# A change to a kernel

A Trainium2 kernel in raw Bass. Each change is traced through the code before it is run; then its result is given, and at the end why.

## The inputs

From the reference program:

~~~python
D_MODEL = 2048
BATCH = 1
SEQ = 512
DEPTH = 1
GDN_HEADS = 8
GDN_DK = 128
GDN_DV = 128
GDN_CONV = 4
GDN_CHUNK = 64
GDN_KEY_W = GDN_HEADS * GDN_DK
GDN_VAL_W = GDN_HEADS * GDN_DV
GDN_QKV_W = 2 * GDN_KEY_W + GDN_VAL_W
MLA_HEADS = 8
MLA_Q_RANK = 512
MLA_KV_RANK = 256
MLA_NOPE = 128
MLA_ROPE = 64
MLA_V = 128
MLA_QK = MLA_NOPE + MLA_ROPE
MLA_VAL_W = MLA_HEADS * MLA_V
ROPE_THETA = 10000.0
Q_BLOCK = 128
NORM_EPS = 1e-6
POS_OFFSET_MAX = 1024
IN_WIDTHS = (
    GDN_QKV_W,
    GDN_VAL_W,
    GDN_HEADS,
    GDN_HEADS,
    MLA_Q_RANK,
    MLA_KV_RANK,
    MLA_ROPE,
    MLA_VAL_W,
    D_MODEL,
    D_MODEL,
)
D_IN = GDN_QKV_W + GDN_VAL_W + 2 * GDN_HEADS + MLA_Q_RANK + MLA_KV_RANK + MLA_ROPE + MLA_VAL_W + 2 * D_MODEL
kernel_name = "gated_deltanet_mla_parallel_hybrid"
_drawn_inputs = setup_inputs
def setup_inputs(seed: int = 0) -> dict:
    key = jax.random.key(seed)
    ks = jax.random.split(key, 18)
    f32 = jnp.float32
    x = jax.random.normal(ks[0], (BATCH, SEQ, D_MODEL), f32)
    offsets = jax.random.randint(ks[1], (BATCH, 1), 0, POS_OFFSET_MAX, dtype=jnp.int32)
    positions = (offsets + jnp.arange(SEQ, dtype=jnp.int32)[None, :]).astype(jnp.int32)
    norm_w = 1.0 + 0.02 * jax.random.normal(ks[2], (DEPTH, D_MODEL), f32)
    w_in = jax.random.normal(ks[3], (DEPTH, D_MODEL, D_IN), f32) * D_MODEL ** -0.5
    conv_w = jax.random.normal(ks[4], (DEPTH, GDN_CONV, GDN_QKV_W), f32) * GDN_CONV ** -0.5
    a_log = jnp.log(jax.random.uniform(ks[5], (DEPTH, GDN_HEADS), f32, 1.0, 16.0))
    dt = jnp.exp(jax.random.uniform(ks[6], (DEPTH, GDN_HEADS), f32, math.log(1e-3), math.log(1e-1)))
    dt_bias = dt + jnp.log(-jnp.expm1(-dt))
    gdn_norm_w = 1.0 + 0.02 * jax.random.normal(ks[7], (DEPTH, GDN_DV), f32)
    q_norm_w = 1.0 + 0.02 * jax.random.normal(ks[8], (DEPTH, MLA_Q_RANK), f32)
    w_uq = jax.random.normal(ks[9], (DEPTH, MLA_Q_RANK, MLA_HEADS * MLA_QK), f32) * MLA_Q_RANK ** -0.5
    kv_norm_w = 1.0 + 0.02 * jax.random.normal(ks[10], (DEPTH, MLA_KV_RANK), f32)
    w_ukv = jax.random.normal(ks[11], (DEPTH, MLA_KV_RANK, MLA_HEADS * (MLA_NOPE + MLA_V)), f32) * MLA_KV_RANK ** -0.5
    proj_a = jax.random.normal(ks[12], (DEPTH, GDN_VAL_W, D_MODEL), f32) * GDN_VAL_W ** -0.5
    proj_b = jax.random.normal(ks[13], (DEPTH, MLA_VAL_W, D_MODEL), f32) * MLA_VAL_W ** -0.5
    w_out = jax.random.normal(ks[14], (DEPTH, D_MODEL, D_MODEL), f32) * D_MODEL ** -0.5
    final_norm_w = 1.0 + 0.02 * jax.random.normal(ks[15], (D_MODEL,), f32)
    return {"x": x, "positions": positions, "norm_w": norm_w, "w_in": w_in, "conv_w": conv_w,
            "a_log": a_log, "dt_bias": dt_bias, "gdn_norm_w": gdn_norm_w, "q_norm_w": q_norm_w,
            "w_uq": w_uq, "kv_norm_w": kv_norm_w, "w_ukv": w_ukv, "proj_a": proj_a,
            "proj_b": proj_b, "w_out": w_out, "final_norm_w": final_norm_w}
def setup_inputs(seed=0):
    import zlib
    import numpy as np
    out = dict(_drawn_inputs(seed))
    spreads = {}
    factors = {'norm_w': 5.218,
     'gdn_norm_w': 8.0,
     'q_norm_w': 8.0,
     'kv_norm_w': 8.0,
     'final_norm_w': 2.746}
    for name, (base, spread) in spreads.items():
        noise = np.random.default_rng([zlib.crc32(name.encode()), seed]).standard_normal(out[name].shape)
        drawn = base * np.exp(spread * noise) if base else spread * noise
        out[name] = __import__('jax').numpy.asarray(drawn.astype(out[name].dtype))
    for name, factor in factors.items():
        out[name] = (out[name] * factor).astype(out[name].dtype)
    return out
~~~

## The kernel

This version passes the check below. Parts that the changes do not touch are left out, as marked.

~~~python
import math
from contextlib import ExitStack
import numpy as np
import concourse.bass as bass
from concourse import mybir
P = 128
D_MODEL, SEQ = 2048, 512
KT = D_MODEL // P
NH = 8
Q_RANK, KV_RANK, ROPE = 512, 256, 64
CQ, CK = Q_RANK // P, KV_RANK // P
NCH = SEQ // P
EPS = 1e-6
SCALE = 1.0 / math.sqrt(128 + ROPE)
TILE = 2048
QT = TILE // 4
T_PRE = 0
N_PRE = CQ + CK + 1
T_QK = T_PRE + N_PRE
# ... lines 20 to 27 left out
AX_X = mybir.AxisListType.X
C_IDENT, C_SWAP, C_FOLD, C_ONES, C_MASKQ, C_MASKG = (n * P for n in range(6))
C_FREQ, C_TURN, C_TURN2PI, C_EPS = (6 * P + n for n in range(4))
N_CONST = 6 * P + 4
P_NORM, P_QN, P_KVN, P_GN = 0, KT, KT + CQ, KT + CQ + CK
P_CONV = P_GN + 1
P_DT = P_CONV + 24 * 4
# ... lines 35 to 40 stand in the diff
    def at(self, i, n):
        return i * self.per_turn + (self.base + n)
def program(nc, xt, x, positions, params, wfinal, stream, consts, masks, out):
    qk_dram = nc.dram_tensor("qk_scratch", [2 * NH, P, SEQ], F32, kind="Internal").ap()
    gb_dram = nc.dram_tensor("gb_scratch", [2 * NH, SEQ], F32, kind="Internal").ap()
    gate_dram = nc.dram_tensor("gate_scratch", [2 * KT, P, SEQ], F32, kind="Internal").ap()
    base_dram = nc.dram_tensor("base_scratch", [64, 16], F32, kind="Internal").ap()
    o_dram = nc.dram_tensor("o_scratch", [2 * NH, P, SEQ], F32, kind="Internal").ap()
    ctx = ExitStack()
    with ctx:
        base = (nc.sbuf_base + 63) // 64 * 64
        at = [base]
        def place(name, shape, dt, size=4, offset=None):
            n = int(np.prod(shape[1:])) * size
            if offset is None:
                offset = at[0]
                at[0] += (n + 63) // 64 * 64
            return nc.alloc_sbuf_tensor_at(name, shape, dt, offset=offset)
        w_raw = [place(f"w_raw{b}", [P, TILE], F32) for b in range(2)]
        w_hi = [place(f"w_hi{b}", [P, TILE], F32R) for b in range(2)]
        w_lo = [place(f"w_lo{b}", [P, TILE], F32R) for b in range(2)]
        const = place("const", [P, N_CONST], F32)
        param = place("param", [P, N_PARAM], F32)
        lmask = place("lmask", [P, 7, P], U8, 1)
# ... lines 65 to 68 left out
        h_hi = place("h_hi", [P, KT, SEQ], F32R)
        h_lo = place("h_lo", [P, KT, SEQ], F32R)
# ... lines 71 to 74 left out
        slots = place("slots", [P, n_slots, SEQ], F32)
        assert n_slots >= 31, n_slots
        m_hi = place("m_hi", [P, KT, SEQ], F32R, offset=c_off)
        m_lo = place("m_lo", [P, KT, SEQ], F32R, offset=c_off + KT * SEQ * 4)
        t_off = c_off + 2 * KT * SEQ * 4
        gate_in = place("gate_in", [P, 2, 2, SEQ], F32, offset=t_off)
# ... lines 81 to 88 stand in the diff
        ssum = place("ssum", [P, NCH, 4], F32, offset=h_off + NCH * D_MODEL * 4 + 8192 + 2048)
        stot = place("stot", [P, NCH, 4], F32, offset=h_off + NCH * D_MODEL * 4 + 8192 + 2112)
        def slot(n):
            return slots[:, n, :]
        def blocks(ap):
            return ap.rearrange("p (c n) -> p c n", c=NCH)
        ident, swap = const[:, C_IDENT:C_IDENT + P], const[:, C_SWAP:C_SWAP + P]
        fold, ones = const[:, C_FOLD:C_FOLD + P], const[:, C_ONES:C_ONES + P]
        mask_q, mask_g = const[:, C_MASKQ:C_MASKQ + P], const[:, C_MASKG:C_MASKG + P]
# ... lines 98 to 103 stand in the diff
        special, pos_f, ang, turns = slot(18), slot(0), slot(1), slot(2)
        pos_i = slot(4).bitcast(I32)
# ... lines 106 to 109 left out
        cv, cv_e, cv_s, cv_q = ([slot(n), slot(n + 1)] for n in (15, 17, 19, 21))
# ... lines 111 to 122 left out
        o_sq, o_ln, o_rs, o_n, o_a, o_b = w_mat, nat, t_mat, kb, q_n, q_x
        bank = [ctx.enter_context(nc.psum_tensor(f"bank{n}", [P, SEQ], F32)) for n in range(8)]
        dense_b = bank[0:2]
        g0, g1, o_bank, misc, a0, a1 = bank[2:8]
        def sem(name):
            return ctx.enter_context(nc.semaphore(name))
# ... lines 129 to 135 left out
        hi_done, lo_done = sem("hi_done"), sem("lo_done")
        dense_done = sem("dense_done")
# ... lines 138 to 140 left out
        def load_tile(sp, base_t, per, i, j):
            b, t = tile_of(base_t, per, i, j)
            sp.wait_ge(lo_done, i * 4 * per + 4 * (base_t + j - 1)) if base_t + j >= 2 else None
            sp.dma_start(w_raw[b][:], stream[t]).then_inc(raw_in[b], 16)
        def split_hi(act, base_t, per, i, j, q):
            b = (base_t + j) % 2
            if q == 0:
                act.wait_ge(raw_in[b], i * 8 * per + 16 * ((base_t + j) // 2 + 1))
            if base_t + j >= 2:
# ... lines 150 to 161 stand in the diff
            nc.tensor.matmul(dst, a_hi, b_hi, start=start, stop=False)
            nc.tensor.matmul(dst, a_hi, b_lo, start=False, stop=False)
            return nc.tensor.matmul(dst, a_lo, b_hi, start=False, stop=stop)
        def dense(pe, base_t, per, i, j, q):
            b = (base_t + j) % 2
            split_wait(pe, base_t, per, i, j, q)
            for k in range(4 * q, 4 * q + 4):
                sl = slice(k * P, (k + 1) * P)
                mm = three(dense_b[b][:], w_hi[b][:, sl], w_lo[b][:, sl], h_hi[:, k, :], h_lo[:, k, :],
                           k == 0, k == KT - 1)
            mm.then_inc(dense_done, 1)
# ... lines 173 to 179 stand in the diff
        cm_done, ch_done, cl_done = sem("cm_done"), sem("ch_done"), sem("cl_done")
        spec_done, rope_v, cs_done, decay_v, decay_a = (sem(n) for n in ("spec_done", "rope_v", "cs_done", "decay_v", "decay_a"))
        gbt_done, gball_done, gb_stored = sem("gbt_done"), sem("gball_done"), sem("gb_stored")
        swap_done, kx_done, fold_done, krope_done = sem("swap_done"), sem("kx_done"), sem("fold_done"), sem("krope_done")
        conv_done, cve_done, cvs_done, cvq_done = sem("conv_done"), sem("cve_done"), sem("cvs_done"), sem("cvq_done")
        cvsum_done, cvln_done, cvrs_done, cvo_done = sem("cvsum_done"), sem("cvln_done"), sem("cvrs_done"), sem("cvo_done")
        qk_stored = [sig("q_stored", 16, 16), sig("k_stored", 16, 16)]
# ... lines 187 to 198 left out
        pv_p, ob_s = sig("pv_p", 1, 1), sig("ob_s", 1, 1)
        ks_p, x_s, vn_p, vn_s, up_p, st_s = sig("ks_p", 3), sig("x_s", 3, 1), sig("vn_p", 4), sig("vn_s", 4, 1), sig("up_p", 3), sig("st_s", 3)
# ... lines 201 to 221 stand in the diff
                    load_tile(sp, T_QK, 2, i, j)
            with sp.Fori(0, NH) as i:
                for j in range(HEAD_TILES):
                    load_tile(sp, T_HEAD, HEAD_TILES, i, j)
            with sp.Fori(0, KT // 2) as i:
                for j in range(2):
                    load_tile(sp, T_MERGE, 2, i, j)
            with sp.Fori(0, 4) as i:
# ... lines 230 to 238 stand in the diff
                if s.base % 16 == 0:
# ... lines 240 to 257 stand in the diff
                pool.dma_start(g_bc, gb_dram[bass.ds(i, 1), :].to_broadcast([P, SEQ])).then_inc(head_in.sem, 16)
                pool.dma_start(b_bc, gb_dram[bass.ds(i + NH, 1), :].to_broadcast([P, SEQ])).then_inc(head_in.sem, 16)
            pool.wait_ge(cl_done, CQ + CK)
# ... lines 261 to 271 stand in the diff
                pool.wait_ge(qk_s.sem, qk_s.at(i, 1))
                pool.wait_ge(ktr_s.sem, ktr_s.at(i, 1))
# ... lines 274 to 294 stand in the diff
                for p in range(2):
                    pool.wait_ge(ya_s[p].sem, ya_s[p].at(i, 2))
                    load_gates(i * 2 + (2 + p), p)
            pool.wait_ge(dense_done, 4 * T_OUT)
            pool.dma_start(y[:], x.rearrange("(c p) d -> p c d", p=P)).then_inc(resid_in, 16)
# ... lines 300 to 324 stand in the diff
                if t >= 2:
                    act.wait_ge(csum_done, t - 1)
                nc.scalar.activation(c_sq[t % 2], dense_b[t % 2][:], ACT.Square).then_inc(csq_done, 1)
# ... lines 328 to 349 left out
            def silu_tanh(i, j):
                act.wait_ge(conv_done, i * 8 + 4 * j + 4)
                nc.scalar.activation(cv_e[j], cv[j], ACT.Tanh, scale=0.5).then_inc(cve_done, 1)
            def square(i, j):
                act.wait_ge(cvs_done, i * 2 + (j + 1))
                nc.scalar.activation(cv_q[j], cv_s[j], ACT.Square).then_inc(cvq_done, 1)
            def norm_factor(n, j):
                act.wait_ge(cvsum_done, n + 1)
                if not (isinstance(n, int) and n == 0):
                    act.wait_ge(cvo_done, n)
# ... lines 360 to 377 stand in the diff
                        split_hi(act, T_HEAD, HEAD_TILES, i, j, q)
                def w_copy(l):
                    act.wait_ge(w_s.sem, w_s.at(i, l))
                    act.wait_ge(y_s.sem, y_s.at(i, l - 1))
                    nc.scalar.copy(w_mat, g1[:]).then_inc(wc_s.sem, 1)
                def exp_scores(b):
# ... lines 384 to 388 left out
                    nc.scalar.activation(prob[b % 2][:, 0:n], src[:, 0:n], ACT.Exp, bias=sc_nb[:, b:b + 1],
                                         scale=SCALE, accum_out=sc_sum[:, b:b + 1]).then_inc(ex_s.sem, 1)
# ... lines 391 to 431 left out
                nc.scalar.copy(k_n, a0[:]).then_inc(kn_s.sem, 1)
                hi(2, 2)
                dense_ready(act, T_HEAD, HEAD_TILES, i, 1)
                nc.scalar.copy(v_tok, a1[:]).then_inc(vt_s.sem, 1)
                hi(2, 3)
# ... lines 437 to 442 stand in the diff
                exp_scores(1)
                z_tanh(0, 2)
                hi(4, 0)
# ... lines 446 to 474 left out
                nc.scalar.activation(o_sq, o_bank[:], ACT.Square).then_inc(osq_s.sem, 1)
                hi(8, 1)
                act.wait_ge(on_p.sem, on_p.at(i, 1))
                nc.scalar.activation(o_ln, misc[:], ACT.Ln, bias=eps, scale=1.0 / P).then_inc(oln_s.sem, 1)
                act.wait_ge(oln_s.sem, oln_s.at(i, 1))
                nc.scalar.activation(o_rs, o_ln, ACT.Exp, scale=-0.5).then_inc(ors_s.sem, 1)
# ... lines 481 to 489 stand in the diff
                        split_hi(act, T_MERGE, 2, i, j + 1, q)
                    act.wait_ge(ym_s.sem, ym_s.at(i, j + 1))
                    nc.scalar.copy(m_hi[:, bass.ds(i * 2 + j, 1), :], ym[:].unsqueeze(1)).then_inc(mh_s, 1)
            def out_turn(i, last):
                for j in range(4):
                    if not (last and j == 3):
                        for q in range(4):
                            split_hi(act, T_OUT, 4, i, j + 1, q)
                for c in range(NCH):
                    act.wait_ge(y_add[c].sem, y_add[c].at(i, 1))
# ... lines 500 to 518 stand in the diff
                if k >= 2:
                    dve.wait_ge(hl_done, k - 1)
                nc.vector.scalar_tensor_tensor(h_tmp[k % 2], xs[k], param[:, P_NORM + k:P_NORM + k + 1], x_rs,
                                               ALU.mult, ALU.mult).then_inc(hm_done, 1)
            def h_low(k):
                dve.wait_ge(hh_done, k + 1)
                nc.vector.tensor_tensor(h_lo[:, k, :], h_tmp[k % 2], h_hi[:, k, :].bitcast(F32),
                                        ALU.subtract).then_inc(hl_done, 1)
            for k in range(KT):
                h_scaled(k)
# ... lines 529 to 534 stand in the diff
            dve.wait_ge(rope_v, 1)
            nc.vector.tensor_scalar(ang, pos_f, const[:, C_FREQ:C_FREQ + 1], None, ALU.mult).then_inc(rope_v, 1)
            dve.wait_ge(rope_v, 2)
            nc.vector.tensor_scalar(turns, ang, 1.0 / (2 * math.pi), const[:, C_TURN:C_TURN + 1],
                                    ALU.mult, ALU.add).then_inc(rope_v, 1)
            dve.wait_ge(rope_v, 3)
# ... lines 541 to 548 stand in the diff
            nc.vector.tensor_scalar(ang, ang, const[:, C_TURN2PI:C_TURN2PI + 1], 3.141592, ALU.add, ALU.min)\
# ... lines 550 to 556 stand in the diff
                n = 0 if j < CQ else 1
# ... lines 558 to 560 left out
                nc.vector.scalar_tensor_tensor(c_tmp[j % 2], c_raw[j], param[:, P_QN + j:P_QN + j + 1], c_rs[n],
                                               ALU.mult, ALU.mult).then_inc(cm_done, 1)
# ... lines 563 to 586 left out
            for c in range(NCH):
                sl = slice(c * P, (c + 1) * P)
# ... lines 589 to 591 left out
            def conv(src, dst, wcol, done, i_wait, n0):
                def tap(k):
                    return param[:, bass.ds(wcol + k, 1)] if not isinstance(wcol, int) else param[:, wcol + k:wcol + k + 1]
                nc.vector.tensor_scalar(dst, src[:], tap(3), None, ALU.mult).then_inc(done, 1)
                for s in range(1, 4):
                    dve.wait_ge(done, i_wait(n0 + s))
                    ins = nc.vector.scalar_tensor_tensor(dst[:, s:SEQ], src[:, 0:SEQ - s], tap(3 - s), dst[:, s:SEQ],
                                                         ALU.mult, ALU.add)
# ... lines 600 to 609 stand in the diff
                nc.vector.scalar_tensor_tensor(cv_s[j], cv_e[j], 1.0, cv[j], ALU.add, ALU.mult).then_inc(cvs_done, 1)
            def qk_norm(n, j, turn):
                dve.wait_ge(cvrs_done, n + 1)
                if turn is not None:
                    dve.wait_ge(qk_stored[j].sem, qk_stored[j].at(turn, 0))
                nc.vector.scalar_tensor_tensor(cv_o[j], cv_s[j], 0.5 * float(P) ** -0.5 if j == 0 else 0.5, cv_rs,
                                               ALU.mult, ALU.mult).then_inc(cvo_done, 1)
            def rope_key():
                dve.wait_ge(swap_done, 1)
                dve.wait_ge(cs_done, 1)
                nc.vector.tensor_tensor(k_x, misc[:], cs[:], ALU.mult).then_inc(kx_done, 1)
                dve.wait_ge(gbt_done, 1)
                gt = o_bank[:].rearrange("p (c n) -> p n c", c=NCH)
                nc.vector.tensor_scalar(gball[:, :, 0:4], gt[:, 0:NH, :], -1.0, None, ALU.mult).then_inc(gball_done, 1)
                nc.vector.tensor_scalar(gball[:, :, 4:8], gt[:, 32:32 + NH, :], 0.5, None, ALU.mult).then_inc(gball_done, 1)
                dve.wait_ge(fold_done, 1)
                nc.vector.tensor_copy(krope[:], a0[:]).then_inc(krope_done, 1)
# ... lines 627 to 643 stand in the diff
                    for q in qs:
                        split_lo(dve, T_HEAD, HEAD_TILES, i, j, q)
# ... lines 646 to 683 left out
                def state_update(c):
                    w(up_p, c + 1)
                    if c == 0:
                        ins = nc.vector.tensor_copy(state, g1[:, 0:P])
# ... lines 688 to 778 left out
                nc.vector.scalar_tensor_tensor(o_n, o_bank[:], param[:, P_GN:P_GN + 1], o_rs, ALU.mult, ALU.mult)\
                    .then_inc(on_s.sem, 1)
                w(on_s, 1)
                nc.vector.scalar_tensor_tensor(o_a, o_n, 0.5, z_a, ALU.mult, ALU.mult).then_inc(oa_s.sem, 1)
# ... lines 783 to 789 stand in the diff
                for j in range(2):
                    for q in range(4):
                        split_lo(dve, T_MERGE, 2, i, j + 1, q)
                    b = (T_MERGE + j) % 2
# ... lines 794 to 801 stand in the diff
                    dve.wait_ge(mh_s, i * 2 + (j + 1))
                    nc.vector.tensor_tensor(m_lo[:, bass.ds(i * 2 + j, 1), :], ym[:].unsqueeze(1),
                                            m_hi[:, bass.ds(i * 2 + j, 1), :].bitcast(F32), ALU.subtract).then_inc(ml_s.sem, 1)
            tok_banks = [g0, g1, o_bank, misc]
            def out_turn(i, last):
                for j in range(4):
                    if not (last and j == 3):
                        for q in range(4):
                            split_lo(dve, T_OUT, 4, i, j + 1, q)
                for c in range(NCH):
                    dve.wait_ge(tok_p, i * 3 + (c + 1)) if c < NCH - 1 else dense_ready(dve, T_OUT, 4, i, 3)
# ... lines 813 to 850 stand in the diff
                if not (isinstance(i, int) and i == 0 and j == 0):
                    pe.wait_ge(cvln_done, i * 2 + j)
                mm(misc[:], ones, cv_q[j], start=True, stop=True).then_inc(cvsum_done, 1)
# ... lines 854 to 861 left out
            for c in range(NCH):
                last = nc.tensor.transpose(o_bank[:, c * P:c * P + P], gb[:, c * P:(c + 1) * P], ident)
# ... lines 864 to 881 left out
            with pe.Fori(0, NH) as i:
# ... lines 883 to 1040 left out
                for n in range(NCH):
                    ins = mm(a0[:, n * P:SEQ], chunk(v_tok, n), p_t[:, n, n * P:SEQ], start=n == 0, stop=n == NCH - 1)
# ... lines 1043 to 1068 left out
                mm(misc[:], ones, o_sq, start=True, stop=True).then_inc(on_p.sem, 1)
                d(7, 2, 3)
            pe.wait_ge(gate_s.sem, gate_s.at(NH - 1, 4))
            with pe.Fori(0, KT // 2) as i:
                for j in range(2):
                    b = (T_MERGE + j) % 2
# ... lines 1075 to 1083 stand in the diff
                        ins.then_inc(dense_done, 1)
            tok_banks = [g0, g1, o_bank, misc]
# ... lines 1086 to 1089 left out
            with pe.Fori(0, 4) as i:
                for j in range(4):
# ... lines 1092 to 1094 left out
                    for c in range(NCH):
                        if j == 0:
                            pe.wait_ge(y_add[c].sem, y_add[c].at(i, 0))
                        for k in range(4):
                            r, tok, sl = 4 * j + k, slice(c * P, (c + 1) * P), slice(k * SEQ, (k + 1) * SEQ)
                            last = c == NCH - 1
                            ins = [mm(tok_banks[c][:], m_hi[:, r, tok], w_hi[b][:, sl], start=r == 0, stop=False),
# ... lines 1102 to 1106 left out
def weight_tiles(w_in, w_uq, w_ukv, proj_a, proj_b, w_out):
    def rows(w):
        return w.reshape(-1, P, w.shape[1]).transpose(1, 0, 2)
    at = np.cumsum([0, 3 * NH * P, NH * P, NH, NH, Q_RANK, KV_RANK, ROPE, NH * P, D_MODEL])
# ... lines 1111 to 1117 left out
    tiles = [rows(columns(c_q + n * P)) for n in range(CQ)] + [rows(columns(c_kv + n * P)) for n in range(CK)]
# ... lines 1119 to 1121 left out
    for h in range(NH):
# ... lines 1123 to 1126 left out
        pad = np.zeros((P, TILE - uq.shape[1] - ukv.shape[1]), w_in.dtype)
        tiles.append(rows(columns(qkv + (2 * NH + h) * P)))
        tiles.append(np.concatenate([uq, ukv, pad], axis=1))
        tiles += [rows(columns(z_b + h * P)), rows(columns(z_a + h * P))]
# ... lines 1131 to 1137 stand in the diff
    return np.ascontiguousarray(np.stack([t.reshape(P, TILE) for t in tiles]))
def constants():
    p = np.arange(P)
    c = np.zeros((P, N_CONST), np.float32)
# ... lines 1142 to 1158 left out
def kernel(x, positions, norm_w, w_in, conv_w, a_log, dt_bias, gdn_norm_w, q_norm_w, w_uq, kv_norm_w,
# ... lines 1160 to 1163 left out
     proj_b, w_out, final_norm_w) = (np.asarray(a) for a in (
         x, positions, norm_w, w_in, conv_w, a_log, dt_bias, gdn_norm_w, q_norm_w, w_uq, kv_norm_w, w_ukv, proj_a,
         proj_b, w_out, final_norm_w))
    xs = np.ascontiguousarray(x[0])
    params = np.zeros((P, N_PARAM), np.float32)
# ... lines 1169 to 1174 left out
    consts, masks = constants()
# ... lines 1176 to 1189 left out
~~~

## The check

Each version is built for the chip and then run in the instruction-level simulator with its race detector on. The run must end, and the outputs must be finite and agree with the reference within bounds. A version can fail by a data race, a semaphore race, a deadlock, NaN or inf, wrong values, a read of memory that it has not written, or a refusal by the build. The simulator fills memory that was never written with NaN and refuses most reads of bytes that still belong to an earlier tile.

## Change 1, to the kernel above

~~~diff
--- before.py
+++ after.py
@@ -35,6 +35,8 @@
 P_ALOG = P_DT + 1
 N_PARAM = P_ALOG + 1
 NEG = -1e30
+HALF = D_MODEL // 2
+N_O = 6
 class Signal:
     def __init__(self, sem, per_turn, base=0):
         self.sem, self.per_turn, self.base = sem, per_turn, base
@@ -81,8 +83,8 @@
         ya = place("ya", [P, SEQ], F32, offset=t_off + 8192)
         yb = place("yb", [P, SEQ], F32, offset=t_off + 10240)
         ym = place("ym", [P, SEQ], F32, offset=t_off + 12288)
-        o_in = place("o_in", [P, 4, SEQ], F32, offset=t_off + 8192)
-        assert t_off + 8192 + 8192 <= nc.sbuf_top
+        o_in = place("o_in", [P, N_O, SEQ], F32, offset=t_off + 8192)
+        assert t_off + 8192 + N_O * 2048 <= nc.sbuf_top
         y = place("y", [P, NCH, D_MODEL], F32, offset=h_off)
         wf = place("wf", [P, D_MODEL], F32, offset=h_off + NCH * D_MODEL * 4)
         ysq = place("ysq", [P, SEQ], F32, offset=h_off + NCH * D_MODEL * 4 + 8192)
@@ -98,6 +100,7 @@
         eps = const[:, C_EPS:C_EPS + 1]
         xs = [slot(k) for k in range(KT)]
         x_sq, x_ln, x_rs, h_tmp = [slot(16), slot(17)], slot(18), slot(19), [slot(20), slot(21)]
+        x_sq2 = h_tmp
         c_raw = [slot(22 + j) for j in range(6)]
         c_sq = [slot(28), slot(29)]
         mask_i = slots[:, 28:30, :].rearrange("p a n -> p (a n)")[:, 0:7 * P].bitcast(I32)
@@ -150,12 +153,12 @@
                 act.wait_ge(dense_done, i * 4 * per + 4 * (base_t + j - 2) + q + 1)
             sl = slice(q * QT, (q + 1) * QT)
             nc.scalar.copy(w_hi[b][:, sl], w_raw[b][:, sl]).then_inc(hi_done, 1)
-        def split_lo(dve, base_t, per, i, j, q):
+        def split_lo(dve, base_t, per, i, j, q, on=nc.vector):
             b = (base_t + j) % 2
             dve.wait_ge(hi_done, i * 4 * per + 4 * (base_t + j) + q + 1)
             sl = slice(q * QT, (q + 1) * QT)
-            nc.vector.tensor_tensor(w_lo[b][:, sl], w_raw[b][:, sl], w_hi[b][:, sl].bitcast(F32),
-                                    ALU.subtract).then_inc(lo_done, 1)
+            on.tensor_tensor(w_lo[b][:, sl], w_raw[b][:, sl], w_hi[b][:, sl].bitcast(F32),
+                             ALU.subtract).then_inc(lo_done, 1)
         def split_wait(pe, base_t, per, i, j, q):
             pe.wait_ge(lo_done, i * 4 * per + 4 * (base_t + j) + q + 1)
         def three(dst, a_hi, a_lo, b_hi, b_lo, start, stop, mid_inc=None):
@@ -173,7 +176,9 @@
         def dense_ready(eng, base_t, per, i, j):
             eng.wait_ge(dense_done, i * 4 * per + 4 * (base_t + j) + 4)
         mask_done = sem("mask_done")
-        const_in, x_in, pos_in = sem("const_in"), [sem(f"x_in{n}") for n in range(4)], sem("pos_in")
+        const_in, param_in, mask_in, pos_in = sem("const_in"), sem("param_in"), sem("mask_in"), sem("pos_in")
+        x_in = [sem(f"x_in{n}") for n in range(KT // 2)]
+        xsq_v, xpair_done = sem("xsq_v"), sem("xpair_done")
         xsq_done, xsum_done, xrs_done = sem("xsq_done"), sem("xsum_done"), sem("xrs_done")
         hm_done, hh_done, hl_done = sem("hm_done"), sem("hh_done"), sem("hl_done")
         craw_done, csq_done, csum_done, crs_done = sem("craw_done"), sem("csq_done"), sem("csum_done"), sem("crs_done")
@@ -201,21 +206,23 @@
         o_p, on_p, oln_s, on_s, oa_s = (sig(n, 1, 1) for n in ("o_p", "on_p", "oln_s", "on_s", "oa_s"))
         osq_s, ors_s = sig("osq_s", 1), sig("ors_s", 1)
         o_st = sig("o_st", 32, 16)
-        o_in_s, oh_s, ol_s = [sem(f"o_in_s{n}") for n in range(4)], sem("oh_s"), sem("ol_s")
+        o_in_s, oh_s, ol_s = [sem(f"o_in_s{n}") for n in range(N_O)], sem("oh_s"), sem("ol_s")
         gate_ld = [sem("gate_ld0"), sem("gate_ld1")]
         ya_s, ym_s, mh_s, ml_s = [sig("ya_s0", 2, 1), sig("ya_s1", 2, 1)], sig("ym_s", 2, 1), sem("mh_s"), sig("ml_s", 2, 1)
         resid_in, wf_in = sem("resid_in"), sem("wf_in")
         tok_p, y_add, ysq_s = sem("tok_p"), [sig(f"y_add{c}", 1, 1) for c in range(NCH)], sig("ysq_s", 4, 1)
-        fin_v, fin_a, yn_s, out_st = sem("fin_v"), sem("fin_a"), sem("yn_s"), sem("out_st")
+        fin_v, fin_a, yw_s, yn_s, yn_a, out_st = (sem(n) for n in ("fin_v", "fin_a", "yw_s", "yn_s", "yn_a", "out_st"))
         block = ctx.enter_context(nc.Block())
         @block.sync
         def _(sp):
             sp.dma_start(const[:], consts).then_inc(const_in, 16)
-            sp.dma_start(param[:], params).then_inc(const_in, 16)
-            sp.dma_start(mask_i, masks).then_inc(const_in, 16)
-            for n in range(4):
-                sp.dma_start(slots[:, 4 * n:4 * n + 4, :], xt[:, 4 * n:4 * n + 4, :]).then_inc(x_in[n], 16)
-            for t in range(T_QK + 2):
+            for n in range(KT // 2):
+                sp.dma_start(slots[:, 2 * n:2 * n + 2, :], xt[:, 2 * n:2 * n + 2, :]).then_inc(x_in[n], 16)
+            sp.dma_start(param[:], params).then_inc(param_in, 16)
+            load_tile(sp, T_PRE, 2, 0, 0)
+            load_tile(sp, T_PRE, 2, 0, 1)
+            sp.dma_start(mask_i, masks).then_inc(mask_in, 16)
+            for t in range(2, T_QK + 2):
                 load_tile(sp, T_PRE, 2, 0, t)
             with sp.Fori(1, NH) as i:
                 for j in range(2):
@@ -230,9 +237,11 @@
                 for j in range(4):
                     load_tile(sp, T_OUT, 4, i, j)
             for c in range(NCH):
-                sp.wait_ge(yn_s, c + 1)
-                sp.dma_start(out[c * P:(c + 1) * P, :], y[:, c, :]).then_inc(out_st, 16)
-            sp.wait_ge(out_st, 16 * NCH)
+                sp.wait_ge(yn_a, c + 1)
+                sp.dma_start(out[c * P:(c + 1) * P, 0:HALF], y[:, c, 0:HALF]).then_inc(out_st, 16)
+                sp.wait_ge(yn_s, 2 * c + 2)
+                sp.dma_start(out[c * P:(c + 1) * P, HALF:D_MODEL], y[:, c, HALF:D_MODEL]).then_inc(out_st, 16)
+            sp.wait_ge(out_st, 32 * NCH)
         @block.gpsimd
         def _(pool):
             for n, s in enumerate(based):
@@ -240,18 +249,18 @@
                     pool.dma_start(base_dram[n:n + 1, :], consts[n:n + 1, 0:16]).then_inc(s.sem, 16)
                 else:
                     pool.sem_inc(s.sem, s.base)
+            for t in range(2):
+                for q in range(4):
+                    split_lo(pool, 0, 2, 0, t, q, on=nc.gpsimd)
             pool.wait_ge(hm_done, KT)
             pool.dma_start(pos_i, positions.to_broadcast([P, SEQ])).then_inc(pos_in, 16)
             pool.wait_ge(decay_v, 11)
             pool.dma_start(gb_dram[0:NH, :], gb[0:NH, :]).then_inc(gb_stored, 16)
             pool.dma_start(gb_dram[NH:2 * NH, :], gb[32:32 + NH, :]).then_inc(gb_stored, 16)
-            with pool.Fori(0, NH) as i:
+            def store_qk(i):
                 for j in range(2):
                     pool.wait_ge(cvo_done, i * 2 + (j + 1))
                     pool.dma_start(qk_dram[i * 2 + j], cv_o[j]).then_inc(qk_stored[j].sem, 16)
-            pool.wait_ge(gb_stored, 32)
-            for j in range(2):
-                pool.wait_ge(qk_stored[j].sem, qk_stored[j].at(NH - 1, 16))
             def load_head(i):
                 pool.dma_start(qh, qk_dram[i * 2]).then_inc(head_in.sem, 16)
                 pool.dma_start(kh, qk_dram[i * 2 + 1]).then_inc(head_in.sem, 16)
@@ -261,11 +270,22 @@
             pool.wait_ge(krope_done, 1)
             pool.wait_ge(gball_done, 2)
             pool.wait_ge(cs_done, 1)
+            pool.wait_ge(gb_stored, 32)
+            store_qk(0)
+            for j in range(2):
+                pool.wait_ge(qk_stored[j].sem, qk_stored[j].at(0, 16))
             load_head(0)
+            with pool.Fori(1, NH) as i:
+                store_qk(i)
+            for j in range(2):
+                pool.wait_ge(qk_stored[j].sem, qk_stored[j].at(NH - 1, 16))
             def head_stores(i):
                 pool.wait_ge(ob_s.sem, ob_s.at(i, 1))
-                pool.dma_start(o_dram[i + NH], o_b).then_inc(o_st.sem, 16)
+                pool.dma_start(o_dram[i], o_b).then_inc(o_st.sem, 16)
                 for n in range(4):
+                    if n == 3:
+                        pool.wait_ge(oa_s.sem, oa_s.at(i, 1))
+                        pool.dma_start(o_dram[i + NH], o_a).then_inc(o_st.sem, 16)
                     pool.wait_ge(gate_s.sem, gate_s.at(i, n + 1))
                     pool.dma_start(gate_dram[i * 4 + n], gate_o[n % 2]).then_inc(gate_st[n % 2].sem, 16)
             with pool.Fori(0, NH - 1) as i:
@@ -274,21 +294,22 @@
                 pool.wait_ge(dec_s.sem, dec_s.at(i, 2))
                 load_head(i + 1)
                 head_stores(i)
-                pool.wait_ge(oa_s.sem, oa_s.at(i, 1))
-                pool.dma_start(o_dram[i], o_a).then_inc(o_st.sem, 16)
+            def load_o(n):
+                pool.dma_start(o_in[:, n % N_O, :], o_dram[n]).then_inc(o_in_s[n % N_O], 16)
+            pool.wait_ge(pv_p.sem, pv_p.at(NH - 1, 1))
+            pool.wait_ge(o_st.sem, o_st.at(NH - 1, 0))
+            for n in range(N_O):
+                load_o(n)
             head_stores(NH - 1)
-            pool.wait_ge(oa_s.sem, oa_s.at(NH - 1, 1))
-            pool.dma_start(o_dram[NH - 1], o_a).then_inc(o_st.sem, 16)
             pool.wait_ge(o_st.sem, o_st.at(NH - 1, 32))
+            for n in range(N_O, 2 * NH):
+                pool.wait_ge(ol_s, n - N_O + 1)
+                load_o(n)
             for p in range(2):
                 pool.wait_ge(gate_st[p].sem, gate_st[p].at(NH - 1, 32))
-            for n in range(2 * NH):
-                if n >= 4:
-                    pool.wait_ge(ol_s, n - 3)
-                pool.dma_start(o_in[:, n % 4, :], o_dram[n]).then_inc(o_in_s[n % 4], 16)
             def load_gates(f, p):
-                pool.dma_start(gate_in[:, p, 0, :], gate_dram[f]).then_inc(gate_ld[p], 16)
-                pool.dma_start(gate_in[:, p, 1, :], gate_dram[f + KT]).then_inc(gate_ld[p], 16)
+                pool.dma_start(gate_in[:, p, 0, :], gate_dram[f + KT]).then_inc(gate_ld[p], 16)
+                pool.dma_start(gate_in[:, p, 1, :], gate_dram[f]).then_inc(gate_ld[p], 16)
             load_gates(0, 0)
             load_gates(1, 1)
             with pool.Fori(0, KT // 2 - 1) as i:
@@ -300,25 +321,28 @@
             pool.dma_start(wf[:], wfinal.to_broadcast([P, D_MODEL])).then_inc(wf_in, 16)
         @block.scalar
         def _(act):
-            act.wait_ge(const_in, 48)
-            for k in range(KT):
-                if k % 4 == 0:
-                    act.wait_ge(x_in[k // 4], 16)
-                if k >= 2:
-                    act.wait_ge(xsum_done, k - 1)
-                nc.scalar.activation(x_sq[k % 2], xs[k], ACT.Square).then_inc(xsq_done, 1)
-            for q in range(4):
-                split_hi(act, 0, 2, 0, 0, q)
-            act.wait_ge(xsum_done, KT)
+            nc.scalar.preload_act_table_set("natural_log_exp_and_others")
+            for n in range(KT // 2):
+                act.wait_ge(x_in[n], 16)
+                if n >= 2:
+                    act.wait_ge(xpair_done, n - 1)
+                nc.scalar.activation(x_sq[n % 2], xs[2 * n], ACT.Square).then_inc(xsq_done, 1)
+            act.wait_ge(const_in, 16)
+            act.wait_ge(param_in, 16)
+            act.wait_ge(xsum_done, KT // 2)
             nc.scalar.activation(x_ln, misc[:], ACT.Ln, bias=eps, scale=1.0 / D_MODEL).then_inc(xrs_done, 1)
             act.wait_ge(xrs_done, 1)
             nc.scalar.activation(x_rs, x_ln, ACT.Exp, scale=-0.5).then_inc(xrs_done, 1)
+            pending = [(t, q) for t in range(2) for q in range(4)]
             for k in range(KT):
+                for t, q in [pending.pop(0)] if pending else []:
+                    split_hi(act, 0, 2, 0, t, q)
                 act.wait_ge(hm_done, k + 1)
                 nc.scalar.copy(h_hi[:, k, :], h_tmp[k % 2]).then_inc(hh_done, 1)
             for t in range(CQ + CK):
                 for q in range(4):
-                    split_hi(act, 0, 2, 0, t + 1, q)
+                    if t != 1:
+                        split_hi(act, 0, 2, 0, max(t + 1, 2), q)
                 dense_ready(act, 0, 2, 0, t)
                 nc.scalar.copy(c_raw[t], dense_b[t % 2][:]).then_inc(craw_done, 1)
                 act.wait_ge(mask_done, 1)
@@ -360,18 +384,24 @@
                 nc.scalar.activation(cv_ln, misc[:], ACT.Ln, bias=eps, scale=0.25).then_inc(cvln_done, 1)
                 act.wait_ge(cvln_done, n + 1)
                 nc.scalar.activation(cv_rs, cv_ln, ACT.Exp, scale=-0.5).then_inc(cvrs_done, 1)
-            def qk_turn(i, first):
+            for q in range(4):
+                split_hi(act, T_QK, 2, 0, 1, q)
+            def qk_turn(i, last=False):
                 for j in range(2):
-                    for q in range(4):
-                        split_hi(act, T_QK, 2, i, j + 1, q)
-                        if q == 1 and not (first and j == 0):
-                            norm_factor(i * 2 + (j - 1), 1 - j)
+                    def hi(*qs):
+                        if not (last and j == 1):
+                            for q in qs:
+                                split_hi(act, T_QK, 2, i, j + 2, q)
+                    hi(0, 1)
                     silu_tanh(i, j)
+                    hi(2)
                     square(i, j)
-            qk_turn(0, True)
-            with act.Fori(1, NH) as i:
-                qk_turn(i, False)
-            norm_factor(2 * NH - 1, 1)
+                    hi(3)
+                    norm_factor(i * 2 + j, j)
+            qk_turn(0)
+            with act.Fori(1, NH - 1) as i:
+                qk_turn(i)
+            qk_turn(NH - 1, True)
             with act.Fori(0, NH) as i:
                 def hi(j, *qs):
                     for q in qs:
@@ -437,6 +467,8 @@
                 hi(3, 0)
                 w_copy(3)
                 hi(3, 1, 2)
+                for j in range(2):
+                    act.wait_ge(qk_stored[j].sem, qk_stored[j].at(NH - 1, 16))
                 exp_scores(0)
                 w_copy(4)
                 hi(3, 3)
@@ -481,9 +513,9 @@
                 hi(8, 2, 3)
                 gate_tanh(3)
             for n in range(2 * NH):
-                act.wait_ge(o_in_s[n % 4], 16 * (n // 4 + 1))
+                act.wait_ge(o_in_s[n % N_O], 16 * (n // N_O + 1))
                 act.wait_ge(dense_done, 4 * (T_MERGE - 1) + n // 4 + 1)
-                nc.scalar.copy(h_hi[:, n, :], o_in[:, n % 4, :]).then_inc(oh_s, 1)
+                nc.scalar.copy(h_hi[:, n, :], o_in[:, n % N_O, :]).then_inc(oh_s, 1)
             with act.Fori(0, KT // 2) as i:
                 for j in range(2):
                     for q in range(4):
@@ -500,19 +532,32 @@
                     act.wait_ge(ysq_s.sem, ysq_s.at(i, c))
                     nc.scalar.activation(ysq[:], y[:, c, bass.ds(i * SEQ, SEQ)], ACT.Square,
                                          accum_out=ssum[:, c, bass.ds(i, 1)]).then_inc(ysq_s.sem, 1)
+                    if last:
+                        final_norm(c)
+            def final_norm(c):
+                act.wait_ge(fin_v, c + 1)
+                nc.scalar.activation(stot[:, c, 1:2], stot[:, c, 0:1], ACT.Ln, bias=eps, scale=1.0 / D_MODEL).then_inc(fin_a, 1)
+                act.wait_ge(fin_a, 2 * c + 1)
+                nc.scalar.activation(stot[:, c, 2:3], stot[:, c, 1:2], ACT.Exp, scale=-0.5).then_inc(fin_a, 1)
+                act.wait_ge(fin_a, 2 * c + 2)
+                act.wait_ge(yw_s, 12)
+                nc.scalar.activation(y[:, c, 0:HALF], y[:, c, 0:HALF], ACT.Copy, scale=stot[:, c, 2:3]).then_inc(yn_a, 1)
+            nc.scalar.preload_act_table_set("natural_log_exp_and_others")
             with act.Fori(0, 3) as i:
                 out_turn(i, False)
             out_turn(3, True)
-            act.wait_ge(fin_v, NCH)
-            nc.scalar.activation(stot[:, :, 1], stot[:, :, 0], ACT.Ln, bias=eps, scale=1.0 / D_MODEL).then_inc(fin_a, 1)
-            act.wait_ge(fin_a, 1)
-            nc.scalar.activation(stot[:, :, 2], stot[:, :, 1], ACT.Exp, scale=-0.5).then_inc(fin_a, 1)
         @block.vector
         def _(dve):
-            dve.wait_ge(const_in, 48)
-            nc.vector.tensor_copy(lmask[:].rearrange("p a n -> p (a n)"), mask_i).then_inc(mask_done, 1)
-            for q in range(4):
-                split_lo(dve, 0, 2, 0, 0, q)
+            for n in range(KT // 2):
+                dve.wait_ge(x_in[n], 16)
+                if n >= 2:
+                    dve.wait_ge(xsum_done, n - 1)
+                nc.vector.tensor_tensor(x_sq2[n % 2], xs[2 * n + 1], xs[2 * n + 1], ALU.mult).then_inc(xsq_v, 1)
+                dve.wait_ge(xsq_v, n + 1)
+                dve.wait_ge(xsq_done, n + 1)
+                nc.vector.tensor_tensor(x_sq2[n % 2], x_sq2[n % 2], x_sq[n % 2], ALU.add).then_inc(xpair_done, 1)
+            dve.wait_ge(param_in, 16)
+            dve.wait_ge(const_in, 16)
             def h_scaled(k):
                 if k == 0:
                     dve.wait_ge(xrs_done, 2)
@@ -529,6 +574,10 @@
                 if k >= 1:
                     h_low(k - 1)
             h_low(KT - 1)
+            for q in range(4):
+                split_lo(dve, 0, 2, 0, 2, q)
+            dve.wait_ge(mask_in, 16)
+            nc.vector.tensor_copy(lmask[:].rearrange("p a n -> p (a n)"), mask_i).then_inc(mask_done, 1)
             dve.wait_ge(pos_in, 16)
             c1, c2, magic = 6.28125, float(np.float32(2 * math.pi - 6.28125)), 1.5 * 2.0 ** 23
             nc.vector.tensor_copy(pos_f, pos_i).then_inc(rope_v, 1)
@@ -541,8 +590,6 @@
             nc.vector.tensor_scalar(turns, turns, magic, -magic, ALU.add, ALU.add).then_inc(rope_v, 1)
             dve.wait_ge(rope_v, 4)
             nc.vector.scalar_tensor_tensor(ang, turns, -c1, ang, ALU.mult, ALU.add).then_inc(rope_v, 1)
-            for q in range(4):
-                split_lo(dve, 0, 2, 0, 1, q)
             dve.wait_ge(rope_v, 5)
             nc.vector.scalar_tensor_tensor(ang, turns, -c2, ang, ALU.mult, ALU.add).then_inc(rope_v, 1)
             dve.wait_ge(rope_v, 6)
@@ -550,7 +597,7 @@
                 .then_inc(rope_v, 1)
             dve.wait_ge(rope_v, 7)
             nc.vector.tensor_scalar(ang, ang, -3.141592, None, ALU.max).then_inc(rope_v, 1)
-            for t in range(2, N_PRE + 1):
+            for t in range(3, N_PRE + 1):
                 for q in range(4):
                     split_lo(dve, 0, 2, 0, t, q)
             def c_scaled(j):
@@ -600,10 +647,10 @@
                     ins.then_inc(done, 1)
             def qk_conv(i, j):
                 dense_ready(dve, T_QK, 2, i, j)
-                b = (T_QK + j) % 2
                 if not (isinstance(i, int) and i == 0):
-                    dve.wait_ge(cve_done, i * 2 + (j - 1)) if j else dve.wait_ge(cve_done, i * 2 - 1)
-                conv(dense_b[b], cv[j], i * 4 + (P_CONV + 32 * j), conv_done, lambda n: i * 8 + n, 4 * j)
+                    dve.wait_ge(cvs_done, i * 2 + (j - 1))
+                conv(dense_b[(T_QK + j) % 2], cv[j], i * 4 + (P_CONV + 32 * j), conv_done, lambda n: i * 8 + n, 4 * j)
+            def qk_silu(i, j):
                 dve.wait_ge(cve_done, i * 2 + (j + 1))
                 if not (isinstance(i, int) and i == 0):
                     dve.wait_ge(cvo_done, i * 2 + (j - 1))
@@ -627,17 +674,24 @@
             for q in range(4):
                 split_lo(dve, T_QK, 2, 0, 1, q)
             rope_key()
-            qk_conv(0, 0)
-            for q in range(4):
-                split_lo(dve, T_QK, 2, 0, 2, q)
-            qk_norm(0, 0, None)
-            qk_conv(0, 1)
-            with dve.Fori(1, NH) as i:
+            def qk_turn(i, last=False):
+                first = isinstance(i, int) and i == 0
                 for j in range(2):
-                    for q in range(4):
-                        split_lo(dve, T_QK, 2, i, j + 1, q)
-                    qk_norm(i * 2 + (j - 1), 1 - j, i if j else i - 1)
+                    def lo(*qs):
+                        if not (last and j == 1):
+                            for q in qs:
+                                split_lo(dve, T_QK, 2, i, j + 2, q)
                     qk_conv(i, j)
+                    lo(0)
+                    if not (first and j == 0):
+                        qk_norm(i * 2 + (j - 1), 1 - j, None if first else i if j else i - 1)
+                    lo(1)
+                    qk_silu(i, j)
+                    lo(2, 3)
+            qk_turn(0)
+            with dve.Fori(1, NH - 1) as i:
+                qk_turn(i)
+            qk_turn(NH - 1, True)
             qk_norm(2 * NH - 1, 1, NH - 1)
             with dve.Fori(0, NH) as i:
                 def lo(j, *qs):
@@ -783,7 +837,7 @@
                 lo(8, 2, 3)
             for n in range(2 * NH):
                 dve.wait_ge(oh_s, n + 1)
-                nc.vector.tensor_tensor(h_lo[:, n, :], o_in[:, n % 4, :], h_hi[:, n, :].bitcast(F32), ALU.subtract)\
+                nc.vector.tensor_tensor(h_lo[:, n, :], o_in[:, n % N_O, :], h_hi[:, n, :].bitcast(F32), ALU.subtract)\
                     .then_inc(ol_s, 1)
             dve.wait_ge(ol_s, 2 * NH)
             with dve.Fori(0, KT // 2) as i:
@@ -794,8 +848,8 @@
                     dense_ready(dve, T_MERGE, 2, i, j)
                     dve.wait_ge(gate_ld[j], i * 32 + 32)
                     dve.wait_ge(ym_s.sem, ym_s.at(i, j))
-                    nc.vector.scalar_tensor_tensor(ya[:], gate_in[:, j, 0, :], 1.0, dense_b[b][:], ALU.add, ALU.mult).then_inc(ya_s[j].sem, 1)
-                    nc.vector.scalar_tensor_tensor(yb[:], gate_in[:, j, 1, :], 1.0, (a0, a1)[b][:], ALU.add, ALU.mult).then_inc(ya_s[j].sem, 1)
+                    nc.vector.scalar_tensor_tensor(yb[:], gate_in[:, j, 0, :], 1.0, dense_b[b][:], ALU.add, ALU.mult).then_inc(ya_s[j].sem, 1)
+                    nc.vector.scalar_tensor_tensor(ya[:], gate_in[:, j, 1, :], 1.0, (a0, a1)[b][:], ALU.add, ALU.mult).then_inc(ya_s[j].sem, 1)
                     dve.wait_ge(ya_s[j].sem, ya_s[j].at(i, 2))
                     dve.wait_ge(ml_s.sem, ml_s.at(i, j))
                     nc.vector.tensor_tensor(ym[:], ya[:], yb[:], ALU.add).then_inc(ym_s.sem, 1)
@@ -813,38 +867,60 @@
                     dve.wait_ge(resid_in, 16)
                     cols = y[:, c, bass.ds(i * SEQ, SEQ)]
                     nc.vector.scalar_tensor_tensor(cols, tok_banks[c][:], 0.5, cols, ALU.mult, ALU.add).then_inc(y_add[c].sem, 1)
+                    if last and c:
+                        final_norm(c - 1)
+                if last:
+                    final_norm(NCH - 1)
+                    return
+                dve.wait_ge(wf_in, 16)
+                for c in range(NCH):
+                    dve.wait_ge(ysq_s.sem, ysq_s.at(i, c + 1))
+                    cols = y[:, c, bass.ds(i * SEQ, SEQ)]
+                    nc.vector.tensor_tensor(cols, cols, wf[:, bass.ds(i * SEQ, SEQ)], ALU.mult).then_inc(yw_s, 1)
+            def final_norm(c):
+                dve.wait_ge(ysq_s.sem, ysq_s.at(3, c + 1))
+                nc.vector.reduce_sum(stot[:, c, 0:1], ssum[:, c, :], AX_X).then_inc(fin_v, 1)
+                dve.wait_ge(fin_a, 2 * c + 2)
+                dve.wait_ge(yw_s, 12)
+                third, fourth = y[:, c, HALF:3 * SEQ], y[:, c, 3 * SEQ:D_MODEL]
+                nc.vector.tensor_scalar(third, third, stot[:, c, 2:3], None, ALU.mult).then_inc(yn_s, 1)
+                nc.vector.scalar_tensor_tensor(fourth, fourth, stot[:, c, 2:3], wf[:, 3 * SEQ:D_MODEL], ALU.mult, ALU.mult)\
+                    .then_inc(yn_s, 1)
             with dve.Fori(0, 3) as i:
                 out_turn(i, False)
             out_turn(3, True)
-            dve.wait_ge(wf_in, 16)
-            dve.wait_ge(ysq_s.sem, ysq_s.at(3, 4))
-            for c in range(NCH):
-                nc.vector.reduce_sum(stot[:, c, 0:1], ssum[:, c, :], AX_X).then_inc(fin_v, 1)
-            dve.wait_ge(fin_a, 2)
-            for c in range(NCH):
-                nc.vector.scalar_tensor_tensor(y[:, c, :], y[:, c, :], stot[:, c, 2:3], wf[:], ALU.mult, ALU.mult)\
-                    .then_inc(yn_s, 1)
         @block.tensor
         def _(pe):
             mm = nc.tensor.matmul
-            pe.wait_ge(const_in, 48)
-            for k in range(KT):
-                pe.wait_ge(xsq_done, k + 1)
-                mm(misc[:], ones, x_sq[k % 2], start=k == 0, stop=k == KT - 1).then_inc(xsum_done, 1)
+            pe.wait_ge(const_in, 16)
+            for n in range(KT // 2):
+                pe.wait_ge(xpair_done, n + 1)
+                mm(misc[:], ones, x_sq2[n % 2], start=n == 0, stop=n == KT // 2 - 1).then_inc(xsum_done, 1)
             def c_sum(j):
                 pe.wait_ge(csq_done, j + 1)
                 if j == 0:
                     pe.wait_ge(xrs_done, 1)
                 dst = misc if j < CQ else o_bank
                 mm(dst[:], ones, c_sq[j % 2], start=j in (0, CQ), stop=j in (CQ - 1, CQ + CK - 1)).then_inc(csum_done, 1)
-            for t in range(N_PRE):
+            for q in range(4):
+                for t in range(2):
+                    split_wait(pe, 0, 2, 0, t, q)
+                    for k in range(4 * q, 4 * q + 4):
+                        if t == 0:
+                            pe.wait_ge(hl_done, k + 1)
+                        sl = slice(k * P, (k + 1) * P)
+                        ins = three(dense_b[t][:], w_hi[t][:, sl], w_lo[t][:, sl], h_hi[:, k, :], h_lo[:, k, :],
+                                    k == 0, k == KT - 1)
+                    if q == 3:
+                        ins.then_inc(dense_done, 4)
+            for t in range(2, N_PRE):
                 for q in range(4):
-                    if t == 0:
-                        pe.wait_ge(hl_done, 4 * q + 4)
-                    if t >= 2 and q == 0:
+                    if q == 0:
                         pe.wait_ge(csq_done, t - 1)
                     dense(pe, 0, 2, 0, t, q)
-                    if q == 1 and t >= 1:
+                    if q == 0 and t == 2:
+                        c_sum(0)
+                    if q == 1:
                         c_sum(t - 1)
             def qk_sum(i, j):
                 pe.wait_ge(cvq_done, i * 2 + (j + 1))
@@ -1075,9 +1151,10 @@
                     pe.wait_ge(ya_s[j].sem, ya_s[j].at(i, 0))
                     for q in range(4):
                         split_wait(pe, T_MERGE, 2, i, j, q)
-                        pe.wait_ge(ol_s, 4 * q + 4)
                         dst = dense_b[b] if q < 2 else (a0, a1)[b]
                         for k in range(4 * q, 4 * q + 4):
+                            if j == 0:
+                                pe.wait_ge(ol_s, k + 1)
                             sl = slice(k * P, (k + 1) * P)
                             ins = three(dst[:], w_hi[b][:, sl], w_lo[b][:, sl], h_hi[:, k, :], h_lo[:, k, :],
                                         k % 8 == 0, k % 8 == 7)
@@ -1131,7 +1208,7 @@
         tiles += [rows(columns(gates + (4 * h + n) * P)) for n in range(4)]
     for f in range(KT):
         sl = slice(f * P, (f + 1) * P)
-        tiles.append(np.concatenate([rows(proj_a[:, sl]), rows(proj_b[:, sl])], axis=1))
+        tiles.append(np.concatenate([rows(proj_b[:, sl]), rows(proj_a[:, sl])], axis=1))
     for n in range(4):
         for g in range(4):
             tiles.append(rows(w_out[g * SEQ:(g + 1) * SEQ, n * SEQ:(n + 1) * SEQ]))
~~~

### Trace

1. The hunks in order.
 - Constants `HALF = 1024` and `N_O = 6`; `o_in` grows from 4 to 6 rows at `t_off + 8192`.
 - `x_sq2 = h_tmp` (slots 20, 21).
 - `split_lo` gets `on=`, so another engine can write `w_lo` and increment `lo_done`.
 - Semaphores: `const_in` is split into three, `x_in` becomes eight, and `xsq_v`, `xpair_done`, `yw_s`, `yn_a` are new.
 - SP: load order, then output in halves.
 - Pool: splits tiles 0 and 1; `store_qk`; early `load_head(0)`; `o_a`/`o_b` swap rows of `o_dram`; early `load_o`; gates swapped.
 - ACT: paired squares, interleaved `split_hi`, new `qk_turn`, a wait before `exp_scores(0)`, per-row final norm.
 - DVE: paired squares, tile 2 split before the mask copy, new `qk_turn`, merge operands swapped, `yw_s` multiplies, `final_norm`.
 - PE: 8 sums on `misc`; tiles 0 and 1 interleaved with `dense_done` +4; merge waits per k. Host: `proj_b` before `proj_a`.

2. Paired squares. ACT writes `x_sq[n % 2]` and increments `xsq_done`. DVE writes `x_sq2[n % 2]`, waits `xsq_v` n+1 and `xsq_done` n+1, adds in place, and increments `xpair_done`. PE waits `xpair_done` n+1 and increments `xsum_done`. At n=2 ACT waits `xpair_done` 1, so the read of slot 16 is over; DVE waits `xsum_done` 1, so the matmul on slot 20 is over. At n=7 the waits are 6 and 6. `h_scaled(0)` rewrites slot 20 only after `xrs_done` 2, which follows `xsum_done` 8. `ones` is ready by `const_in` 16. This closes.

3. Who increments `lo_done` now? Pool gives increments 1 to 4 for tile 0 and 5 to 8 for tile 1, q=0..3. DVE follows with tile 2 right after `h_low(KT - 1)`, giving 9 to 12 if it comes last. Previously one engine gave every increment. Each wait therefore needs the order Pool 8 before DVE 1.

4. What holds the first DVE increment? `split_lo(dve, 0, 2, 0, 2, 0)` waits `hi_done` 8+0+1 = 9. ACT's ninth increment is `split_hi` of tile 2, q=0, which waits `raw_in[0]` 32 and `dense_done` 0+0+0+1 = 1. The tile 2 load waits `lo_done` 4*(2-1) = 4, which is Pool's tile 0 only.

5. When does `dense_done` reach 1? PE runs q outer, t inner:
 - (q0,t0) waits `lo_done` 1, (q0,t1) waits 5;
 - (q1,t0) 2, (q1,t1) 6;
 - (q2,t0) 3, (q2,t1) 7;
 - (q3,t0) 4, and here `ins.then_inc(dense_done, 4)` fires;
 - (q3,t1) waits 8 only afterwards.
 So `dense_done` 4 certifies seven Pool increments and not the eighth.

6. Could another wait close the gap? Pool's eighth split waits only `hi_done` 8. ACT issues those eight in `pending`, at k=0..7, with no wait on `lo_done`. DVE before tile 2 waits on `x_in`, `xsum_done`, `xsq_v`, `xsq_done`, `param_in`, `const_in`, `xrs_done`, `hh_done`, `hl_done`; none comes from Pool. `pos_in`, which Pool raises after its splits, is waited on by DVE only after tile 2. The mask load on SP precedes tile 2 and involves no Pool result. The gap stays open.

7. The consequence in values. With `lo_done` at 7 and Pool still in tile 1, q=3, PE finishes (q3,t0), ACT rounds tile 2, q=0, and DVE increments to 8. The PE wait `lo_done >= 8` for tile 1, q=3 can then pass on DVE's increment while `w_lo[1][:, 1536:2048]` is unwritten. SP's `load_tile` for tile 3 also waits `lo_done` 8 and could overwrite `w_raw[1]` under Pool's read. The overview in the Trainium skill states that engines run in parallel and meet only through semaphores, so queue positions on Pool and DVE give no order. Two different increments can meet one wait.

8. Is the Pool operation itself legal? `tensor_tensor` subtract takes SBUF operands only, `w_raw`, `w_hi` and `w_lo`; no PSUM is involved, and each partition stays in its own core. Rounding of an F32R output there is not described by the Trainium skill. Nothing printed refuses it.

9. `dense_done` totals: +4 for tile 0 and +4 for tile 1 leave 8, as before. `dense_ready(act, 0, 2, 0, 0)` waits 4, and tile 3's `split_hi` waits 5 to 8, which tile 1's increment meets. ACT does tile 2's `split_hi` before waiting `mask_done`, and DVE copies the mask after tile 2's `split_lo`, so no cycle forms. PE's `c_sum(0)` moves to t=2, q=0 after `csq_done` 1, which is also consistent.

10. `qk_turn`. In turn (i, j) ACT emits `hi(0, 1)` for tile j+2 after the dense tile j, then tanh, square, `norm_factor`. DVE does conv, `lo(0)`, `qk_norm` of the previous turn, `lo(1)`, silu, `lo(2, 3)`. `norm_factor(n)` waits `cvo_done` n, given by DVE's preceding `qk_norm`, which needs only the earlier `cvrs_done`. The last split at i=7, j=0 is qk tile 16, the first head tile, as formerly. Slot aliasing in `load_head(0)` depends on left-out lines.

11. Output end. For c=1, DVE does `y_add[1]` and then `final_norm(0)`, waiting `ysq_s` for row 0 and `fin_a` 2; ACT after square 0 waits `fin_v` 1, then gives `fin_a` 1 and 2. `yw_s` reaches 12 from three turns of four, before turn 3. ACT scales columns 0 to 1023, already multiplied by `wf`; DVE scales 1024 to 1535, and multiplies by `wf` in 1536 to 2047 only. Every column gets one factor of each. SP waits `yn_a` c+1 and `yn_s` 2c+2; the total is 32*4 = 128. Closed.

12. Merge. `o_dram[i]` now holds `o_b`, `proj_b` leads each tile, k below 8 goes to `dense_b`, and `gate_in[:, j, 0]` comes from `gate_dram[f + KT]`. All four swaps agree. In `o_in`, load n=6 waits `ol_s` 1, and semaphore n % 6 reaches 16*(n//6+1). The preloaded rows 0 to 5 belong to heads 0 to 5, covered by `o_st.at(7, 0)`.

13. Weighing. The other places close or rest on left-out lines. The unordered pair on `lo_done`, Pool's eighth against DVE's first, is present in the dependency structure on every schedule even if Pool usually finishes early. It comes in the prologue, before the other phases. The forecast is a semaphore race on `lo_done`; the possible data race on `w_lo[1]` and `w_raw[1]` follows from it.

Verdict before the run: it fails with a semaphore race (chance of passing: 12 in 100).

### Result

The version failed with a semaphore race.

~~~text
SemaphoreRace: DVE (I-1704) increments semaphore 103:lo_done from 8 to 9 and is not ordered after SP (I-97)'s wait for it >= 8, which can be met by Pool (I-378) (incremented it to 8) and also by this update: on hardware the wait may pass after either.
~~~

## Trying a fix

Steps 3 to 7 found it: DVE's tile 2, q=0 split takes `lo_done` from 8 to 9 unordered after Pool's eighth, so SP's tile 3 wait for 8 may count either. DVE must wait for Pool's eight first, which also covers PE's wait for 8.

~~~diff
--- before.py
+++ after.py
@@ -575,4 +575,5 @@
                     h_low(k - 1)
             h_low(KT - 1)
+            dve.wait_ge(lo_done, 8)
             for q in range(4):
                 split_lo(dve, 0, 2, 0, 2, q)
~~~

DVE's ninth increment now follows the eight Pool increments, so no wait for 8 or fewer can count it. No cycle forms: Pool needs only `hi_done` 1 to 8, and ACT's first eight splits need the first two loads and earlier `h_low` turns, all ahead of the new wait. The remaining risk is a second fault hidden behind the first, chiefly early `load_head(0)` or the larger `o_in`, whose aliases rest on left-out lines. Chance of passing: 77 in 100.

The patched version passed the check.

The run confirms that the change passes the check once DVE is held for Pool's eighth split; the patched version was not run on a chip. The patch cures the fault and leaves Pool's splits in place. It gives up the overlap of Pool's last split of tile 1 with DVE's first split of tile 2. The forecast's worry over aliases for `load_head(0)` and `o_in` rested on left-out lines, and no second fault showed.

## Why change 1 failed

The rule behind the message, for a `>=` wait and increments of 1 as here: an increment that the wait did not count must be ordered after that wait or after the increments that it counted. Before the change DVE gave every printed `lo_done` increment in its own program order, which protected these lines.

By the code a chip could be harmed if Pool is late: the tile 3 DMA would overwrite `w_raw[1]` while Pool reads it, and PE's wait could pass with `w_lo[1]` columns 1536 to 2047 unwritten. Not run.

The trace in hindsight. Steps 3 to 7 decided it: step 5 counted the Pool increments that `dense_done` certifies, and step 6 found no other wait that closes the gap. Step 7 put PE's wait first, but it also named SP's, which is the one in the message.

Recounted, one clause of step 10 is false: `qk_norm` does not need only `cvrs_done`, since with a `turn` given it also waits `dve.wait_ge(qk_stored[j].sem, qk_stored[j].at(turn, 0))`, a signal that Pool's stores raise. The last sentence of step 3 is too wide: the waits for 1 to 7 do not need Pool's eighth before DVE's first, since DVE's first increment is ordered after them through `dense_done`, `raw_in[0]` and `hi_done`. Steps 4 to 7 hold.

Step 10's slot aliasing in `load_head(0)` rested on left-out lines, and step 8's F32R rounding on Pool was left open; the patched version shows that the check accepts both.

To carry over. When part of a sequence of increments of one counting semaphore moves to another engine, count at the hand-over which of the first engine's increments the second engine's waits certify. If the last is missing, a wait for that count can be met by either engine, unless the second engine's increments are ordered after that wait.
